# A change to a kernel

A Trainium2 kernel in raw Bass. Each change is traced through the code before it is run; then its result is given, and at the end why.

## The inputs

From the reference program:

~~~python
D_MODEL = 1024
BATCH = 1
SEQ = 256
DEPTH = 1
HEAD_DIM = 64
MIX_WIDTH = D_MODEL
A_WIDTH = D_MODEL // 4
A_HEADS = A_WIDTH // HEAD_DIM
A_DK = HEAD_DIM
A_DV = HEAD_DIM
B_WIDTH = D_MODEL // 2
B_BLOCKS = B_WIDTH // HEAD_DIM
B_CONV = 4
LRU_C = 8.0
C_WIDTH = MIX_WIDTH - A_WIDTH - B_WIDTH
C_HEADS = C_WIDTH // HEAD_DIM
C_DV = HEAD_DIM
C_DK = C_DV // 2
C_GATE_RANK = 16
C_GATE_NORM = 16.0
CHUNK = 64
D_FF = 2688
FFN_CONV = 3
EPS = 1e-6
F_FLOOR = 1e-20
IN_SIZES = (A_HEADS * A_DK, A_HEADS * A_DK, A_HEADS * A_DV, A_HEADS * A_DV,
            B_WIDTH, B_WIDTH,
            C_HEADS * C_DK, C_HEADS * C_DK, C_WIDTH, C_WIDTH, C_GATE_RANK)
IN_SPLITS = tuple(int(s) for s in np.cumsum(IN_SIZES)[:-1])
IN_COLS = int(sum(IN_SIZES))
DEPTH_2 = 2
BLK = 128
GRID_W = 64
WIN_HEADS = 4
WIN_KV_HEADS = 2
WINDOW = 128
MLA_HEADS = 4
MLA_Q_RANK = 256
MLA_KV_RANK = 128
MLA_NOPE = 64
MLA_ROPE = 32
MLA_V = 64
AX_HEADS = 4
AX_KV_HEADS = 2
DIFF_HEADS = 4
DIFF_QK = 32
def setup_inputs(seed=0):
    out = dict(first_inputs(seed))
    for name, value in second_inputs(seed + 1).items():
        if name != "x":
            out[name + "_2"] = value
    return out
def setup_inputs(seed=0):
    import zlib
    import numpy as np
    out = dict(_drawn_inputs(seed))
    spreads = {}
    factors = {'hgrn_norm': 3.765,
     'rg_b_a': 8.0,
     'rg_b_x': 4.866,
     'gla_b_gate': 4.128,
     'gla_norm': 3.719,
     'win_sink_2': 8.0,
     'mla_q_norm_2': 8.0,
     'mla_kv_norm_2': 8.0,
     'ax_q_norm_2': 8.0,
     'ax_k_norm_2': 8.0,
     'diff_subln_2': 8.0}
    for name, (base, spread) in spreads.items():
        noise = np.random.default_rng([zlib.crc32(name.encode()), seed]).standard_normal(out[name].shape)
        drawn = base * np.exp(spread * noise) if base else spread * noise
        out[name] = jnp.asarray(drawn.astype(out[name].dtype))
    for name, factor in factors.items():
        out[name] = (out[name] * factor).astype(out[name].dtype)
    return out
~~~

## The kernel

This version passes the check below. Parts that the changes do not touch are left out, as marked.

~~~python
from contextlib import ExitStack
import numpy as np
import concourse.bass as bass
from concourse import mybir
from concourse.alu_op_type import AluOpType as ALU
F32 = mybir.dt.float32
BF16 = mybir.dt.bfloat16
I32 = mybir.dt.int32
F32R = mybir.dt.float32r
ACT = mybir.ActivationFunctionType
X = mybir.AxisListType.X
P = 128
S = 256
M = S // P
D = 1024
KD = D // P
HALF = 512
HD = 64
A_Q, A_F, A_I, A_G, B_X, B_G, C_Q, C_K, C_V, C_G, C_LR = 0, 256, 512, 768, 1024, 1536, 2048, 2176, 2304, 2560, 2816
IN1 = 2832
LR_RANK = 16
DFF1 = 2688
FT1 = DFF1 // P
EPS1 = 1e-6
F_FLOOR = 1e-20
LEVELS = [1, 2, 4, 8, 16, 32, 64, 128]
CHUNK = 64
BANK_HEADS = [[(0, 0, 64, 0), (2, 0, 64, 1), (4, 0, 32, 2)],
# ... lines 29 to 31 left out
BANK_SLOT = [0, 3, 6, 7]
LAYERS = 2
IN2 = 2208
WIN_Q, WIN_K, WIN_V = 0, 256, 384
MLA_Q, MLA_KV, MLA_KR = 512, 768, 896
AX_Q, AX_V = 928, 1312
DF_Q, DF_K, DF_V = 1440, 1696, 1952
NOPE, ROPE = 64, 32
# ... lines 40 to 42 left out
ALPHA = float((2 * LAYERS) ** 0.25)
WCOLS = 256
# ... lines 45 to 55 left out
    def angles(pos, dim):
        inv = (np.float32(10000.0) ** (-np.arange(0, dim, 2, dtype=np.float32) / np.float32(dim))).astype(np.float32)
        a = pos.astype(np.float32)[:, None] * inv[None, :]
        return np.cos(a).astype(np.float32), np.sin(a).astype(np.float32)
# ... lines 60 to 76 left out
CONSTS = {"ident": (P, P), "win_bias": (P, M, 4, S), "dif_bias": (P, M, 4, S), "rope": (P, M, 6, 16),
          "masks": (P, 7, P), "keep": (P, 2, 3, S), "lam_init": (LAYERS, 2)}
class Counter:
    def __init__(self, nc, ctx, name):
        self.sem, self.n = ctx.enter_context(nc.semaphore(name)), 0
    def tick(self, ins, by=1):
        ins.then_inc(self.sem, by)
        self.n += by
        return (self, self.n)
def program(nc, A, C, out):
    ctx = ExitStack()
    with ctx:
        def sb(name, shape, dt=F32):
            return ctx.enter_context(nc.sbuf_tensor(name, shape, dt))
        pe, act, dve, pool, sp = nc.tensor, nc.scalar, nc.vector, nc.gpsimd, nc.sync
        bank = [ctx.enter_context(nc.psum_tensor(f"bank{i}", [P, HALF], F32)) for i in range(8)]
        counters = []
        def counter(name):
            counters.append(Counter(nc, ctx, name))
            return counters[-1]
        c_pe, c_act, c_dve, c_pool = (counter(n) for n in ("pe_steps", "act_steps", "dve_steps", "pool_steps"))
        c_gu = [counter(f"gate_up_loaded{i}") for i in range(2)]
        c_dn = [counter(f"down_loaded{i}") for i in range(2)]
        c_gu_hi = [counter(f"gate_up_hi{i}") for i in range(2)]
        c_dn_hi = [counter(f"down_hi{i}") for i in range(2)]
        c_gu_lo = [counter(f"gate_up_split{i}") for i in range(2)]
        c_dn_lo = [counter(f"down_split{i}") for i in range(2)]
        c_gate, c_up, c_down, c_conv, c_gelu, c_prod, c_ahi, c_alo = (counter(n) for n in (
            "gate_done", "up_done", "down_done", "conv_done", "nonlin_done", "product_done", "product_hi", "product_split"))
        c_par = counter("parameters_loaded")
        c_gain = counter("gains_loaded")
        c_gain2, c_row2, c_ln2 = counter("layer_gains_loaded"), counter("layer_rows_loaded"), counter("layer_ln_loaded")
        c_ident = counter("identity_loaded")
        c_uq = counter("mla_weights_loaded")
        c_row = counter("rows_loaded")
        c_lng = counter("ln_rows_loaded")
        c_out = counter("output_stored")
        def need(eng, *marks):
            best = {}
            for c, v in marks:
                best[id(c)] = (c, max(v, best.get(id(c), (c, 0))[1]))
            for c, v in best.values():
                if v > 0:
                    eng.wait_ge(c.sem, v)
        def did(eng, ins):
            return {id(pe): c_pe, id(act): c_act, id(dve): c_dve, id(pool): c_pool}[id(eng)].tick(ins)
        in_flight = []
        def land():
            need(sp, *in_flight)
            in_flight.clear()
        def fresh_counters():
            nc.all_engine_barrier()
            for c in counters:
                if c not in (c_gain, c_row, c_lng):
                    sp.sem_clear(c.sem)
                    c.n = 0
            for c in (*c_gu_lo, *c_dn_lo):
                sp.sem_inc(c.sem, 1)
                c.n = 1
            nc.all_engine_barrier()
            ring_state.update(next=0, staged_free=[[], []], split_free=[[], []], dn_staged_free=[[], []], dn_split_free=[[], []])
            x_ok.clear()
        st_gu = [sb(f"st_gu{i}", [P, KD * WCOLS]) for i in range(2)]
        hi_gu = [sb(f"hi_gu{i}", [P, KD * WCOLS], F32R) for i in range(2)]
        lo_gu = [sb(f"lo_gu{i}", [P, KD * WCOLS], F32R) for i in range(2)]
        st_dn = [sb(f"st_dn{i}", [P, D]) for i in range(2)]
        hi_dn = [sb(f"hi_dn{i}", [P, D], F32R) for i in range(2)]
        lo_dn = [sb(f"lo_dn{i}", [P, D], F32R) for i in range(2)]
        x = sb("x", [P, M, D])
        n = sb("n", [P, M, D])
        xTh = sb("xTh", [P, KD, S], F32R)
        xTl = sb("xTl", [P, KD, S], F32R)
        proj = sb("proj", [P, M, IN2])
        act32 = sb("act32", [P, 2, S])
        actTh = sb("actTh", [P, 2, S], F32R)
        actTl = sb("actTl", [P, 2, S], F32R)
        nonlin = sb("nonlin", [P, 2, S])
        conv = sb("conv", [P, 2, S])
        ident = sb("ident", [P, P])
        zeros = sb("zeros", [P, HALF], BF16)
        rows = sb("rows", [P, P])
        rows2 = sb("rows2", [P, P])
        par1 = sb("par1", [P, 60])
        parc = sb("parc", [P, 4, FT1])
        lnT = sb("lnT", [P, 6, KD])
        gb = sb("gb", [P, 2, D])
        stats = sb("stats", [P, M, 2, 6])
        mv = sb("mv", [P, M, 2])
        ms = sb("ms", [P, M])
        sd = sb("sd", [P, M])
        rs = sb("rs", [P, M])
        nmr = sb("nmr", [P, M])
        gbo = sb("gbo", [P, M, D])
        big = sb("big", [P, 12900])
        class Carve:
            def __init__(self):
                self.at = 0
            def __call__(self, *shape):
                size = int(np.prod(shape))
                v = big[:, self.at:self.at + size]
                self.at += size
                assert self.at <= 12900, self.at
                if len(shape) == 2:
                    v = v.rearrange("p (a b) -> p a b", a=shape[0])
                if len(shape) == 3:
                    v = v.rearrange("p (a b c) -> p a b c", a=shape[0], b=shape[1])
                if len(shape) == 4:
                    v = v.rearrange("p (a b c d) -> p a b c d", a=shape[0], b=shape[1], c=shape[2])
                return v
        def bc(ap, axis, count):
            shape = list(ap.shape)
            shape.insert(axis, count)
            return ap.unsqueeze(axis).to_broadcast(shape)
        def all_partitions(ap1d, width):
            return ap1d.rearrange("(a n) -> a n", a=1).to_broadcast([P, width])
        ring_state = {"next": 0, "staged_free": [[], []], "split_free": [[], []], "dn_staged_free": [[], []], "dn_split_free": [[], []]}
        def mm3(o, lhs, rhs, start, stop, **kw):
            pe.matmul(o, lhs[0], rhs[0], start=start, stop=False, **kw)
            pe.matmul(o, lhs[0], rhs[1], start=False, stop=False, **kw)
            return pe.matmul(o, lhs[1], rhs[0], start=False, stop=stop, **kw)
        def prepare(dram, width=WCOLS, low_by=dve):
            i = ring_state["next"]
            ring_state["next"] = 1 - i
            need(sp, *ring_state["staged_free"][i])
            v = st_gu[i][:, :].rearrange("p (k n) -> p k n", k=KD)
            ld = c_gu[i].tick(sp.dma_start(v[:, :, 0:width], dram.rearrange("(k p) n -> p k n", p=P)), 16)
            hv = hi_gu[i][:, :].rearrange("p (k n) -> p k n", k=KD)
            lv = lo_gu[i][:, :].rearrange("p (k n) -> p k n", k=KD)
            need(act, ld, *ring_state["split_free"][i])
            h = c_gu_hi[i].tick(act.activation(hv[:, :, 0:width], v[:, :, 0:width], ACT.Copy))
            need(low_by, h)
            lo = c_gu_lo[i].tick(low_by.tensor_tensor(lv[:, :, 0:width], v[:, :, 0:width], hv[:, :, 0:width].bitcast(F32), ALU.subtract))
            ring_state["staged_free"][i] = [lo]
            return i, lo, width, hv, lv
# ... lines 211 to 231 left out
            def high(k):
                ps = temps[k % 4] if bias else bank[4 + k % 4][:, 0:S]
                need(act, full_ok[k])
                hi = xTh[:, k, :]
                hi_ok[k] = did(act, act.activation(hi, ps, ACT.Copy, scale=gain(k)) if gain and not bias else act.activation(hi, ps, ACT.Copy))
# ... lines 237 to 260 left out
            def add(m, h):
                xs = x[:, m, h * HALF:(h + 1) * HALF]
                if added:
                    need(dve, added[m], *x_ok)
                    xd[m, h] = did(dve, dve.scalar_tensor_tensor(out=xs, in0=xs, scalar=alpha, in1=bank[2 * m + h][:, :],
                                                                 op0=ALU.mult, op1=ALU.add))
            def statistics(m, h):
                need(dve, *([xd[m, h]] if added else []))
                bn[m, h] = did(dve, dve.bn_stats(stats[:, m, h, :], x[:, m, h * HALF:(h + 1) * HALF]))
# ... lines 270 to 282 left out
            def scales(m, k):
                one = slice(m, m + 1)
                need(dve, k)
                k = did(dve, dve.reciprocal(rs[:, one], sd[:, one]))
                if centred:
                    need(dve, k)
                    k = did(dve, dve.scalar_tensor_tensor(out=nmr[:, one], in0=mv[:, m, 0:1], scalar=-1.0, in1=rs[:, one], op0=ALU.mult, op1=ALU.mult))
                return k
# ... lines 291 to 324 left out
        def update_x(*ready):
            nonlocal x_ok
            need(pool, *ready)
            for m in range(M):
                k = did(pool, pool.tensor_tensor(x[:, m, :], n[:, m, :], gb[:, 0, :], ALU.mult))
                need(pool, k)
                k = did(pool, pool.tensor_tensor(x[:, m, :], x[:, m, :], gb[:, 1, :], ALU.add))
            x_ok = [k]
        def token_chunk(prepared, out_of, ready):
            slot, split, width, hv, lv = prepared
            need(pe, split, *ready)
            ts = []
            for m in range(M):
                ms_ = slice(m * P, (m + 1) * P)
                for k in range(KD):
                    i = mm3(out_of(m), (xTh[:, k, ms_], xTl[:, k, ms_]), (hv[:, k, 0:width], lv[:, k, 0:width]), k == 0, k == KD - 1)
                ts.append(did(pe, i))
            ring_state["split_free"][slot] = [ts[-1]]
            return ts
        def out_product(w_dram, ahead, ready):
            chunks = list(ahead)
            for c in range(D // WCOLS):
                ts = token_chunk(chunks[c], lambda m: bank[2 * m + c // 2][:, (c % 2) * WCOLS:(c % 2 + 1) * WCOLS], ready)
                if c + 2 < D // WCOLS:
                    chunks.append(prepare(w_dram[:, (c + 2) * WCOLS:(c + 3) * WCOLS]))
            return ts
        def gu_view(buf, i):
            return buf[i][:, :].rearrange("p (w k n) -> p w k n", w=2, k=KD)
        def ffn_loads(gate_w, up_w, down_w):
            ring_state["next"] = 0
            for t in range(2):
                need(sp, *ring_state["staged_free"][t])
                for w, dram in ((0, gate_w), (1, up_w)):
                    c_gu[t].tick(sp.dma_start(gu_view(st_gu, t)[:, w], dram(t).rearrange("(k p) n -> p k n", p=P)), 16)
            for t in range(2):
                need(sp, *ring_state["dn_staged_free"][t])
                c_dn[t].tick(sp.dma_start(st_dn[t][:, :], down_w(t)), 16)
        def first_high(t, gu):
            loaded, hi_c, staged, hi, free = (c_gu, c_gu_hi, st_gu, hi_gu, "split_free") if gu else (c_dn, c_dn_hi, st_dn, hi_dn, "dn_split_free")
            need(act, (loaded[t], loaded[t].n), *ring_state[free][t])
            hi_c[t].tick(act.activation(hi[t][:, :], staged[t][:, :], ACT.Copy))
        def first_low(eng, t, gu):
            hi_c, lo_c, staged, hi, lo = (c_gu_hi, c_gu_lo, st_gu, hi_gu, lo_gu) if gu else (c_dn_hi, c_dn_lo, st_dn, hi_dn, lo_dn)
            need(eng, (hi_c[t], hi_c[t].n))
            lo_c[t].tick(eng.tensor_tensor(lo[t][:, :], staged[t][:, :], hi[t][:, :].bitcast(F32), ALU.subtract))
        def ffn_ahead(*weights):
            ffn_loads(*weights)
            for t in range(2):
                first_high(t, True)
                first_low(pool, t, True)
            first_high(0, False)
        def ffn_ahead_rest():
            first_low(dve, 0, False)
            first_high(1, False)
            first_low(dve, 1, False)
        def ffn(gate_w, up_w, down_w, tiles, ready, convolved):
            base = {id(c): c.n for c in counters}
            turns = -(-tiles // 2)
            def at(c, count):
                return base[id(c)] + count
            need(pe, *ready)
            for b in range(4):
                pe.matmul(bank[b][:, :], zeros[:, 0:P], zeros[:, :], start=True, stop=False, skip_group_check=True)
            need(dve, *ready)
            need(act, *ready)
            def split_next(it, t, which):
                if which == "gu":
                    act.wait_ge(c_gu[t].sem, at(c_gu[t], it * 32 + 32))
                    act.wait_ge(c_up.sem, at(c_up, it * 2 + t + 1))
                    act.activation(hi_gu[t][:, :], st_gu[t][:, :], ACT.Copy).then_inc(c_gu_hi[t].sem, 1)
                    dve.wait_ge(c_gu_hi[t].sem, at(c_gu_hi[t], it + 1))
                    dve.tensor_tensor(lo_gu[t][:, :], st_gu[t][:, :], hi_gu[t][:, :].bitcast(F32), ALU.subtract).then_inc(c_gu_lo[t].sem, 1)
                else:
                    act.wait_ge(c_dn[t].sem, at(c_dn[t], it * 16 + 16))
                    act.wait_ge(c_down.sem, at(c_down, it * 2 + t + 1))
                    act.activation(hi_dn[t][:, :], st_dn[t][:, :], ACT.Copy).then_inc(c_dn_hi[t].sem, 1)
                    dve.wait_ge(c_dn_hi[t].sem, at(c_dn_hi[t], it + 1))
                    dve.tensor_tensor(lo_dn[t][:, :], st_dn[t][:, :], hi_dn[t][:, :].bitcast(F32), ALU.subtract).then_inc(c_dn_lo[t].sem, 1)
            summed = []
            def turn(it, here, ahead, last=False):
                for t in range(ahead):
                    sp.wait_ge(c_gu_lo[t].sem, at(c_gu_lo[t], it))
                    for w, dram in ((0, gate_w), (1, up_w)):
                        sp.dma_start(gu_view(st_gu, t)[:, w], dram(it * 2 + (2 + t)).rearrange("(k p) n -> p k n", p=P)).then_inc(c_gu[t].sem, 16)
                for t in range(ahead):
                    sp.wait_ge(c_dn_lo[t].sem, at(c_dn_lo[t], it))
                    sp.dma_start(st_dn[t][:, :], down_w(it * 2 + (2 + t))).then_inc(c_dn[t].sem, 16)
                for t in range(here):
                    g, u = bank[4 + t], bank[6 + t]
                    hv, lv = gu_view(hi_gu, t), gu_view(lo_gu, t)
                    pe.wait_ge(c_gu_lo[t].sem, at(c_gu_lo[t], it))
                    for w, b, c in ((0, g, c_gate), (1, u, c_up)):
                        for k in range(KD):
                            i = mm3(b[:, 0:S], (hv[:, w, k, :], lv[:, w, k, :]), (xTh[:, k, :], xTl[:, k, :]), k == 0, k == KD - 1)
                        i.then_inc(c.sem, 1)
                    act.wait_ge(c_gate.sem, at(c_gate, it * 2 + t + 1))
                    if convolved:
                        tap_at = (lambda tap: parc[:, tap, bass.ds(it * 2 + t, 1)])
                        act.activation(conv[:, t, :], g[:, 0:S], ACT.Identity, scale=tap_at(2), bias=tap_at(3)).then_inc(c_conv.sem, 1)
                        for tap in (1, 0):
                            lag = 2 - tap
                            cs = conv[:, t, lag:S]
# ... lines 427 to 441 left out
                    if t < ahead:
                        split_next(it, t, "gu")
                for t in range(here):
                    pe.wait_ge(c_alo.sem, at(c_alo, it * 2 + t + 1))
                    pe.wait_ge(c_dn_lo[t].sem, at(c_dn_lo[t], it))
                    for m in range(M):
                        for h in range(2):
                            hs = slice(h * HALF, (h + 1) * HALF)
                            ts = slice(m * P, (m + 1) * P)
                            i = mm3(bank[2 * m + h][:, :], (actTh[:, t, ts], actTl[:, t, ts]), (hi_dn[t][:, hs], lo_dn[t][:, hs]),
                                    False, last and t == here - 1, skip_group_check=True)
                        if last and t == here - 1:
                            summed.append(did(pe, i))
                    if not last:
                        i.then_inc(c_down.sem, 1)
                for t in range(ahead):
                    split_next(it, t, "dn")
            act.preload_act_table(ACT.Gelu_apprx_tanh if convolved else ACT.Silu)
            with nc.Fori(0, tiles // 2 - 1) as it:
                turn(it, 2, 2)
            turn(tiles // 2 - 1, 2, tiles % 2, tiles % 2 == 0)
            if tiles % 2:
                turn(tiles // 2, 1, 0, True)
            act.preload_act_table(ACT.Sqrt)
            for t in range(2):
                uses = (tiles + 1 - t) // 2 - 1
                for cs, per in ((c_gu, 32), (c_dn, 16), (c_gu_hi, 1), (c_dn_hi, 1), (c_gu_lo, 1), (c_dn_lo, 1)):
                    cs[t].n += per * uses
            for c, per in ((c_gate, 1), (c_up, 1), (c_gelu, 1), (c_prod, 1), (c_ahi, 1), (c_alo, 1), (c_conv, 3 if convolved else 0)):
                c.n += per * tiles
            c_down.n += tiles - (tiles % 2 or 2)
            t = summed[-1]
            ring_state.update(next=0, staged_free=[[(c_gu_lo[i], c_gu_lo[i].n)] for i in range(2)], split_free=[[t], [t]],
                              dn_staged_free=[[(c_dn_lo[i], c_dn_lo[i].n)] for i in range(2)], dn_split_free=[[t], [t]])
            return summed
        def layer_vectors(l):
            for name, width in (("mla_q_norm_2", 256), ("mla_kv_norm_2", 128), ("ax_q_norm_2", 64), ("ax_k_norm_2", 64),
                                ("diff_subln_2", 64), ("win_sink_2", 4)):
                c_gain2.tick(sp.dma_start(gv[name], all_partitions(A[name][l], width)), 16)
            c_gain2.tick(sp.dma_start(gv["lam"], all_partitions(A["diff_lambda_2"][l].rearrange("a b -> (a b)"), 128)), 16)
            c_gain2.tick(sp.dma_start(gv["init"], all_partitions(C["lam_init"][l], 2)), 16)
            c_row2.tick(sp.dma_start(rows[0:24, :], A["ln_g_2"][l].rearrange("a (k p) -> (a k) p", p=P)), 16)
            c_row2.tick(sp.dma_start(rows[24:48, :], A["ln_b_2"][l].rearrange("a (k p) -> (a k) p", p=P)), 16)
            in_flight.extend([(c_gain2, c_gain2.n), (c_row2, c_row2.n)])
        def swiglu_weights(l, i):
            wgu, wd = A["ffn_w_gu_2"][l, i], A["ffn_w_down_2"][l, i]
            return (lambda j: wgu[:, bass.ds(j * P, P)], lambda j: wgu[:, bass.ds(j * P + DFF2, P)],
                    lambda j: wd[bass.ds(j * P, P), :])
        def layer(l):
            update_x()
            t = did(pe, pe.transpose(bank[4][:, 0:48], rows[0:48, :], ident[0:48, 0:48]))
            need(dve, t)
            ln_ok = did(dve, dve.tensor_copy(lnT[:, :, :].rearrange("p a b -> p (a b)"), bank[4][:, 0:48]))
            need(act, ln_ok)
            def ln_rows(i, free):
                need(sp, *free)
                c_ln2.tick(sp.dma_start(gb[:, 0, :], all_partitions(A["ln_g_2"][l, i], D)), 16)
                return c_ln2.tick(sp.dma_start(gb[:, 1, :], all_partitions(A["ln_b_2"][l, i], D)), 16)
            gb_in = ln_rows(0, x_ok)
            summed = ffn(*swiglu_weights(l, 0), FT2, [ln_ok], False)
            W2 = A["w_in_2"][l]
            starts = list(range(0, IN2, WCOLS))
            def w_in_chunk(c, **kw):
                return prepare(W2[:, starts[c]:min(starts[c] + WCOLS, IN2)], min(WCOLS, IN2 - starts[c]), **kw)
            prepared = [w_in_chunk(0, low_by=pool), w_in_chunk(1, low_by=pool)]
            done = norm(summed, ALPHA, EPS2, True, lambda k: lnT[:, 0, k:k + 1], lambda k: lnT[:, 3, k:k + 1], token_gain=gb_in)
            freed = [list(done), list(done)]
            chunk_ok = []
            for ci, c0 in enumerate(starts):
                width = min(WCOLS, IN2 - c0)
                b0 = 2 * (ci % 2)
                t = token_chunk(prepared[ci], lambda m: bank[b0 + m][:, 0:width], freed[ci % 2])
                need(dve, t[0])
                need(act, t[1])
                k1 = did(dve, dve.tensor_copy(proj[:, 0, c0:c0 + width], bank[b0][:, 0:width]))
                k2_ = did(act, act.activation(proj[:, 1, c0:c0 + width], bank[b0 + 1][:, 0:width], ACT.Copy))
                freed[ci % 2] = [k1, k2_]
                chunk_ok += [k1, k2_]
                if ci + 2 < len(starts):
                    prepared.append(w_in_chunk(ci + 2))
            W2o = A["w_out_2"][l]
            out_ahead = [prepare(W2o[:, c * WCOLS:(c + 1) * WCOLS]) for c in range(2)]
            wuq3 = st_dn[0][:, 0:768].rearrange("p (k n) -> p k n", k=2)
            wukv2 = st_dn[1][:, 0:HALF]
            need(sp, *ring_state["dn_staged_free"][0], *ring_state["dn_staged_free"][1])
            uq_in = c_uq.tick(sp.dma_start(wuq3, A["mla_w_uq_2"][l].rearrange("(k p) n -> p k n", p=P)), 16)
            ukv_in = c_uq.tick(sp.dma_start(wukv2, A["mla_w_ukv_2"][l]), 16)
            gb_in = ln_rows(1, x_ok)
            lp = gv["lam"].rearrange("p (a b) -> p a b", a=4)
            lsum, lexp, lam = small[:, 0, 0:2], small[:, 1, 0:2], small[:, 2, 0:1]
            k = did(dve, dve.tensor_tensor(sq2[:, 0:64].rearrange("p (a b) -> p a b", a=2), lp[:, 0:4:2, :], lp[:, 1:4:2, :], ALU.mult))
            need(dve, k)
            k = did(dve, dve.tensor_reduce(lsum, sq2[:, 0:64].rearrange("p (a b) -> p a b", a=2), X, ALU.add))
            need(act, k)
            k = did(act, act.activation(lexp, lsum, ACT.Exp))
            need(dve, k)
            k = did(dve, dve.tensor_tensor(lam, lexp[:, 0:1], lexp[:, 1:2], ALU.subtract))
            need(dve, k)
            lam_ok = did(dve, dve.tensor_tensor(lam, lam, gv["init"][:, 0:1], ALU.add))
            nsink = small[:, 3, 0:4]
            sink_ok = did(dve, dve.tensor_scalar(nsink, gv["win_sink_2"], -1.0, None, ALU.mult))
            mq = n[:, :, 0:384].rearrange("p m (h d) -> p m h d", d=96)
            mkk = n[:, :, 384:768].rearrange("p m (h d) -> p m h d", d=96)
            mv_ = n[:, :, 768:1024].rearrange("p m (h d) -> p m h d", d=HD)
            hr = hq[:, :, 8:16]
            mark = {}
            tr_free = {6: tuple(done), 7: tuple(done)}
            def sums_of_squares():
                need(act, *chunk_ok)
                for m in range(M):
                    did(act, act.activation(cn[m][:, 0:256], proj[:, m, MLA_Q:MLA_Q + 256], ACT.Square, accum_out=hq[:, m, 0:1]))
                    k = did(act, act.activation(cn[m][:, 256:384], proj[:, m, MLA_KV:MLA_KV + 128], ACT.Square, accum_out=hq[:, m, 1:2]))
                mark["sq"] = k
                for m in range(M):
                    need(dve, (c_dve, c_dve.n))
                    k = did(dve, dve.tensor_tensor(sq2, proj[:, m, AX_Q:AX_Q + 384], proj[:, m, AX_Q:AX_Q + 384], ALU.mult))
                    need(dve, k)
                    k = did(dve, dve.tensor_reduce(hq[:, m, 2:8], sq2.rearrange("p (h d) -> p h d", d=HD), X, ALU.add))
            def rstd():
                need(dve, mark["sq"], (c_dve, c_dve.n))
                did(dve, dve.tensor_scalar(hr[:, :, 0:1], hq[:, :, 0:1], 1.0 / 256, EPS2, ALU.mult, ALU.add))
                did(dve, dve.tensor_scalar(hr[:, :, 1:2], hq[:, :, 1:2], 1.0 / 128, EPS2, ALU.mult, ALU.add))
                k = did(dve, dve.tensor_scalar(hr[:, :, 2:8], hq[:, :, 2:8], 1.0 / HD, EPS2, ALU.mult, ALU.add))
                need(act, k)
                mark["sd"] = did(act, act.activation(hr, hr, ACT.Sqrt))
            def latents():
                need(dve, mark["sd"])
                k = did(dve, dve.reciprocal(hr, hr))
                need(dve, k)
                for m in range(M):
                    did(dve, dve.scalar_tensor_tensor(out=cn[m][:, 0:256], in0=proj[:, m, MLA_Q:MLA_Q + 256], scalar=hr[:, m, 0:1],
                                                      in1=gv["mla_q_norm_2"], op0=ALU.mult, op1=ALU.mult))
                    mark["cn"] = did(dve, dve.scalar_tensor_tensor(out=cn[m][:, 256:384], in0=proj[:, m, MLA_KV:MLA_KV + 128],
                                                                   scalar=hr[:, m, 1:2], in1=gv["mla_kv_norm_2"], op0=ALU.mult, op1=ALU.mult))
            def axial_gains():
                need(pool, *chunk_ok, mark["cn"])
                for m in range(M):
                    axh = proj[:, m, AX_Q:AX_Q + 384].rearrange("p (h d) -> p h d", d=HD)
                    k = did(pool, pool.tensor_tensor(axh, axh, bc(hr[:, m, 2:8], 2, HD), ALU.mult))
                    need(pool, k)
                    did(pool, pool.tensor_tensor(axh[:, 0:4], axh[:, 0:4], bc(gv["ax_q_norm_2"], 1, 4), ALU.mult))
                    did(pool, pool.tensor_tensor(axh[:, 4:6], axh[:, 4:6], bc(gv["ax_k_norm_2"], 1, 2), ALU.mult))
            def latents_T():
                for j in range(3):
                    b = 6 + j % 2
                    need(pe, mark["cn"], *tr_free[b])
                    for m in range(M):
                        i = pe.transpose(bank[b][:, m * P:(m + 1) * P], cn[m][:, j * P:(j + 1) * P], ident[:, :])
                    t = did(pe, i)
                    need(act, t)
                    mark["cT"] = did(act, act.activation(cT[:, j, :], bank[b][:, 0:S], ACT.Copy))
                    tr_free[b] = (mark["cT"],)
            def up_projections(m):
                need(pe, mark["cT"], uq_in, ukv_in, *tr_free[6], *tr_free[7])
                for k_ in range(2):
                    pe.matmul(bank[6][:, 0:384], cT[:, k_, m * P:(m + 1) * P], wuq3[:, k_, :], start=(k_ == 0), stop=(k_ == 1))
                t = did(pe, pe.matmul(bank[7][:, :], cT[:, 2, m * P:(m + 1) * P], wukv2, start=True, stop=True))
                ring_state["dn_staged_free"] = [[t], [t]]
                need(act, t, *x_ok)
# ... lines 601 to 607 left out
            def rotate(m, a, b_, cosv, sinv, heads):
                t1, t2 = (rt[:, m, z, 0:16 * heads].rearrange("p (h d) -> p h d", d=16) for z in range(2))
                cv, sv = bc(cosv, 1, heads), bc(sinv, 1, heads)
                need(pool, (c_pool, c_pool.n))
                did(pool, pool.tensor_tensor(t1, a, sv, ALU.mult))
                k = did(pool, pool.tensor_tensor(t2, b_, sv, ALU.mult))
                need(pool, k)
                did(pool, pool.tensor_tensor(a, a, cv, ALU.mult))
                k = did(pool, pool.tensor_tensor(b_, b_, cv, ALU.mult))
                need(pool, k)
                did(pool, pool.tensor_tensor(a, a, t2, ALU.subtract))
                return did(pool, pool.tensor_tensor(b_, b_, t1, ALU.add))
            def rotations(m):
                rp = rope[:, m, :].rearrange("p (a b) -> p a b", a=6)
                axh = proj[:, m, AX_Q:AX_Q + 384].rearrange("p (h d) -> p h d", d=HD)
                for hf in range(2):
                    mark["ax"] = rotate(m, axh[:, :, 32 * hf:32 * hf + 16], axh[:, :, 32 * hf + 16:32 * hf + 32],
                                        rp[:, 2 + hf, :], rp[:, 4 + hf, :], 6)
                kr = proj[:, m, MLA_KR:MLA_KR + 32].rearrange("p (a b) -> p a b", a=2)
                k = rotate(m, kr[:, 0:1, :], kr[:, 1:2, :], rp[:, 0, :], rp[:, 1, :], 1)
                need(pool, k, mark["up"])
                did(pool, pool.tensor_copy(mkk[:, m, :, 64:96], bc(proj[:, m, MLA_KR:MLA_KR + 32], 1, 4)))
                mark["mla"] = rotate(m, mq[:, m, :, 64:80], mq[:, m, :, 80:96], rp[:, 0, :], rp[:, 1, :], 4)
# ... lines 631 to 634 left out
            def views(kind):
                if kind == "win":
                    return ([(lambda m, h=h: proj[:, m, WIN_Q + h * HD:WIN_Q + (h + 1) * HD]) for h in range(4)],
                            [(lambda m, h=h: proj[:, m, WIN_K + h * HD:WIN_K + (h + 1) * HD]) for h in range(2)], HD)
                if kind == "mla":
                    return ([(lambda m, h=h: mq[:, m, h, :]) for h in range(4)], [(lambda m, h=h: mkk[:, m, h, :]) for h in range(4)], 96)
                if kind == "ax":
                    return ([(lambda m, h=h: proj[:, m, AX_Q + h * HD:AX_Q + (h + 1) * HD]) for h in range(4)],
                            [(lambda m, h=h: proj[:, m, AX_Q + 256 + h * HD:AX_Q + 256 + (h + 1) * HD]) for h in range(2)], HD)
                return ([(lambda m, h=h: proj[:, m, DF_Q + h * HD:DF_Q + (h + 1) * HD]) for h in range(4)],
                        [(lambda m, h=h: proj[:, m, DF_K + h * HD:DF_K + (h + 1) * HD]) for h in range(4)], HD)
# ... lines 646 to 679 left out
            def stage0(u):
# ... lines 681 to 685 left out
                for z in range(2):
# ... lines 687 to 691 left out
                    i = pe.matmul(bank[i2][:, z * S:(z + 1) * S], q_[r0:r0 + dim, qh, m * P:(m + 1) * P], k_[r0:r0 + dim, kh, :],
                                  start=True, stop=True)
                    if kind == "dif" and z == 0:
                        need(pe, did(pe, i))
# ... lines 696 to 710 left out
                else:
                    src = s3
                k = did(dve, dve.tensor_reduce(nm, src, X, ALU.max, negate=True))
                need(dve, k)
                if kind == "win":
# ... lines 716 to 787 left out
            need(act, sink_ok)
            transposes("win")
            for u in range(len(units) + 2):
                if u < len(units):
                    stage0(u)
                    if u + 3 < len(units) and units[u + 3][0] not in ready_t:
                        while pieces and units[u + 3][0] in ("ax", "mla"):
                            pieces.pop(0)()
                        transposes(units[u + 3][0])
                if 1 <= u <= len(units):
                    stage1(u - 1)
                if 2 <= u:
                    o_ok = stage2(u - 2)
                if pieces:
                    pieces.pop(0)()
            need(dve, o_ok)
            for m in range(M):
                d3 = om[m][:, 768:1024]
                need(dve, (c_dve, c_dve.n))
                k = did(dve, dve.tensor_tensor(sq2[:, 0:256], d3, d3, ALU.mult))
                need(dve, k)
                k = did(dve, dve.tensor_reduce(hq[:, m, 0:4], sq2[:, 0:256].rearrange("p (h d) -> p h d", d=HD), X, ALU.add))
            need(dve, k)
            k = did(dve, dve.tensor_scalar(hq[:, :, 0:4], hq[:, :, 0:4], 1.0 / HD, EPS2, ALU.mult, ALU.add))
            need(act, k)
            k = did(act, act.activation(hq[:, :, 0:4], hq[:, :, 0:4], ACT.Sqrt))
            need(dve, k)
            k = did(dve, dve.reciprocal(hq[:, :, 0:4], hq[:, :, 0:4]))
            need(dve, k)
            k = did(dve, dve.tensor_scalar(hq[:, :, 0:4], hq[:, :, 0:4], gv["init"][:, 1:2], None, ALU.mult))
            need(dve, k)
            for m in range(M):
                d3 = om[m][:, 768:1024].rearrange("p (h d) -> p h d", d=HD)
                k = did(dve, dve.tensor_tensor(d3, d3, bc(hq[:, m, 0:4], 2, HD), ALU.mult))
                need(dve, k)
                k = did(dve, dve.tensor_tensor(d3, d3, bc(gv["diff_subln_2"], 1, 4), ALU.mult))
            ct = transpose_tiles(gbo, None, None, [k], extra=(*tr_free[6], *tr_free[7]))
            summed = out_product(W2o, out_ahead, [*ct, *[z for d_ in (bank_s, bank_t) for v in d_.values() for z in v]])
            ffn_ahead(*swiglu_weights(l, 1))
            done = norm(summed, ALPHA, EPS2, True, lambda k: lnT[:, 1, k:k + 1], lambda k: lnT[:, 4, k:k + 1], token_gain=gb_in)
            ffn_ahead_rest()
            need(sp, *ct)
            layer_vectors((l + 1) % LAYERS)
            in_flight.append(ln_rows(2, x_ok))
            summed = ffn(*swiglu_weights(l, 1), FT2, done, False)
            ffn_ahead(*swiglu_weights((l + 1) % LAYERS, 0))
            norm(summed, ALPHA, EPS2, True, lambda k: lnT[:, 2, k:k + 1], lambda k: lnT[:, 5, k:k + 1])
            ffn_ahead_rest()
            land()
        def scatter_rows(dst_rows, at, dram1d, count):
            c_row.tick(pool.dma_start(dst_rows[at:at + count, :], dram1d.rearrange("(a n) -> a n", n=P)), 16)
        ident_in = c_ident.tick(sp.dma_start(ident[:, :], C["ident"]), 16)
        k0 = did(pool, pool.memset(zeros[:, :], 0.0))
        c = Carve()
        o_tok = n
        ig = proj[:, :, 0:D]
        gq, gk, lf = c(3, S), c(3, S), c(3, S)
        cum = c(2, 3, S)
        dd, ee = c(3 * S), c(3 * S)
        sil = big[:, c.at:c.at + 4 * S].rearrange("p (a b) -> p a b", a=4)
        qs = c(2, 3, S)
        ks = c(2, 3, S)
        zf = ks[:, 0, 0:2, :]
        keep_at = c.at
        scoreT = [c(8, P) for _ in range(3)]
        keep = big[:, keep_at:keep_at + 2 * 3 * S].rearrange("p (a b c) -> p a b c", a=2, b=3)
        masks = c(7, P)
        gain_bc = proj[:, 0, 1552:2064].rearrange("p (a b) -> p a b", a=2)
        hsum, hrs = c(M, 8), c(M, 8)
        PARS = [("norm_mix", 8), ("norm_ffn", 8), ("norm_final", 8), ("rg_b_a", 4), ("rg_b_x", 4), ("rg_lambda", 4),
                ("rg_conv_w", 16), ("rg_conv_b", 4), ("gla_b_gate", 1), ("hgrn_lower_bounds", 2)]
        off, at = {}, 0
        for name, count in PARS:
            v = A[name]
            v = v if len(v.shape) == 1 else (v.rearrange("a n -> (a n)") if len(v.shape) == 2 else v.rearrange("a b n -> (a b n)"))
            scatter_rows(rows, at, v, count)
            off[name] = at
            at += count
        n_par = at
        scatter_rows(rows2, 0, A["ffn_conv_w"].rearrange("a b n -> (a b n)"), 3 * FT1)
        scatter_rows(rows2, 3 * FT1, A["ffn_conv_b"].rearrange("a n -> (a n)"), FT1)
        rows_in = (c_row, c_row.n)
        def load_x(m):
            return c_out.tick(sp.dma_start(x[:, m, :], A["x"][0, m * P:(m + 1) * P, :]), 16)
        x_in = [load_x(m) for m in range(M)]
        x_in = [x_in[-1]]
        par_in = []
        par_in.append(c_par.tick(sp.dma_start(masks, C["masks"].bitcast(F32)), 16))
        par_in.append(c_par.tick(sp.dma_start(keep, C["keep"]), 16))
        par_in.append(c_gain.tick(pool.dma_start(gain_bc[:, 0, :], all_partitions(A["hgrn_norm"][0], 256)), 16))
        par_in.append(c_gain.tick(pool.dma_start(gain_bc[:, 1, :], all_partitions(A["gla_norm"][0], 256)), 16))
        need(pe, ident_in, rows_in)
        pe.transpose(bank[0][:, 0:n_par], rows[0:n_par, :], ident[0:n_par, 0:n_par])
        t = did(pe, pe.transpose(bank[0][:, P:P + 4 * FT1], rows2[0:4 * FT1, :], ident[0:4 * FT1, 0:4 * FT1]))
        need(dve, t)
        did(dve, dve.tensor_copy(par1[:, 0:n_par], bank[0][:, 0:n_par]))
        par_ok = did(dve, dve.tensor_copy(parc[:, :, :].rearrange("p a b -> p (a b)"), bank[0][:, P:P + 4 * FT1]))
        def col(name, i=0, count=1):
            return par1[:, off[name] + i:off[name] + i + count]
# ... lines 887 to 891 left out
        W = A["w_in"][0]
        prepared = [prepare(W[:, A_Q:A_Q + 256]), prepare(W[:, A_F:A_F + 256])]
        hT_ok = norm([], 1.0, EPS1, False, lambda k: col("norm_mix", k), None)
        spl = c(4)
        e1 = did(act, act.activation(spl, col("rg_lambda", 0, 4), ACT.Exp, scale=-1.0))
# ... lines 897 to 915 left out
        def xp(b):
            return xpv[:, b // 2, b % 2, :]
# ... lines 918 to 934 left out
        def t_block(chunk, c0, width, b, evacuate):
            slot, split, _, hv, lv = chunk
            need(pe, split)
            need(pe, *t_freed.get(b, ()))
            for k in range(KD):
                i = mm3(bank[b][:, 0:S], (hv[:, k, c0:c0 + P], lv[:, k, c0:c0 + P]), (xTh[:, k, :], xTl[:, k, :]), k == 0, k == KD - 1)
            t = did(pe, i)
            ring_state["split_free"][slot] = [t]
            e = evacuate(bank[b][0:width, 0:S], t)
            t_freed[b] = (e,)
            return t, e
        def copy_by(eng, dst, scale=None):
            def go(src, t):
                need(eng, t)
                if eng is dve:
                    return did(dve, dve.tensor_copy(dst, src) if scale is None else dve.tensor_scalar(dst, src, scale, None, ALU.mult))
                return did(act, act.activation(dst, src, ACT.Copy) if scale is None else act.activation(dst, src, ACT.Copy, scale=scale))
            return go
        need(pe, *hT_ok)
        _, q0 = t_block(prepared[0], 0, P, 4, copy_by(dve, gq[:, 0, :]))
        _, q1 = t_block(prepared[0], P, P, 5, copy_by(act, gq[:, 1, :]))
        prepared.append(prepare(W[:, C_Q:C_Q + 256]))
        _, f0 = t_block(prepared[1], 0, P, 6, copy_by(dve, zf[:, 0, :]))
        _, f1 = t_block(prepared[1], P, P, 7, copy_by(act, zf[:, 1, :]))
        prepared.append(prepare(W[:, C_LR:C_LR + LR_RANK], LR_RANK))
        _, q2 = t_block(prepared[2], 0, P, 4, copy_by(dve, gq[:, 2, :], 32 ** -0.5))
        _, k2 = t_block(prepared[2], P, P, 5, copy_by(act, gk[:, 2, :]))
        _, l0 = t_block(prepared[3], 0, LR_RANK, 6, copy_by(dve, lr[0:LR_RANK, :]))
        rest = [A_I, A_G, C_V, C_G, B_X, B_X + 256, B_G, B_G + 256]
        prepared = [prepare(W[:, c0:c0 + WCOLS]) for c0 in rest[0:2]]
        need(act, f0, f1)
        sg = did(act, act.activation(ee[:, 0:512], zf.rearrange("p a b -> p (a b)"), ACT.Sigmoid))
# ... lines 967 to 974 left out
        need(pe, *t_freed[7])
        t = did(pe, pe.matmul(bank[7][:, 0:S], wup[0:LR_RANK, :], lr[0:LR_RANK, :], start=True, stop=True))
        need(dve, t)
        z2 = dd[:, 0:S]
# ... lines 979 to 998 left out
        for j in range(4):
            b0 = 2 * (j % 2)
            t = token_chunk(prepared[j], lambda m: bank[b0 + m][:, 0:WCOLS], [t_freed[b0]] if b0 in t_freed else [])
            for m in range(M):
                need(act, t[m])
                ig_ok = did(act, act.activation(ig[:, m, j * 256:j * 256 + 256], bank[b0 + m][:, 0:WCOLS], ACT.Copy))
            t_freed[b0] = ig_ok
            prepared.append(prepare(W[:, rest[j + 2]:rest[j + 2] + WCOLS]))
        need(act, zx)
        for j in range(4):
            for z in range(2):
                b = 2 * (j % 2) + z
                dst = xp(b)[:, 3:3 + S] if j < 2 else gbt[:, b, :]
                t, bg = t_block(prepared[4 + j], z * P, P, 4 + b, copy_by(act, dst))
                bx = bg if j < 2 else bx
            if j + 6 < len(rest):
                prepared.append(prepare(W[:, rest[j + 6]:rest[j + 6] + WCOLS]))
        out_ahead = [prepare(A["w_out"][0][:, c0:c0 + WCOLS]) for c0 in (0, WCOLS)]
        need(dve, bx)
# ... lines 1018 to 1024 left out
        for b in range(4):
            pe.matmul(bank[4 + b // 2][:, (b % 2) * S:(b % 2 + 1) * S], wab[:, 0, b, :], xc[:, b, :], start=True, stop=True)
            i = pe.matmul(bank[6 + b // 2][:, (b % 2) * S:(b % 2 + 1) * S], wab[:, 1, b, :], xc[:, b, :], start=True, stop=True)
        t = did(pe, i)
        need(dve, t)
# ... lines 1030 to 1072 left out
        for lev in range(len(LEVELS) + 1):
# ... lines 1074 to 1097 left out
            for kt, qt, dst in pairs:
# ... lines 1099 to 1101 left out
                for r in range(3):
                    for b in range(4):
                        if r < len(BANK_HEADS[b]):
                            head, base, rws, blk = BANK_HEADS[b][r]
                            i = pe.matmul(bank[bs[b]][:, r * P:(r + 1) * P], kk[base:base + rws, blk, kt * P:(kt + 1) * P],
                                          qq[base:base + rws, blk, qt * P:(qt + 1) * P], start=True, stop=True)
                t = did(pe, i)
                need(dve, t)
# ... lines 1110 to 1125 left out
        for m in range(M):
            for b in range(4):
                for r, (head, _, _, _) in enumerate(BANK_HEADS[b]):
# ... lines 1129 to 1131 left out
                    if m:
                        pe.matmul(o, scoreT[2][:, sl, :], ig[:, 0, v0:v0 + HD], start=True, stop=False)
                    i = pe.matmul(o, scoreT[m][:, sl, :], ig[:, m, v0:v0 + HD], start=(m == 0), stop=True)
        t = did(pe, i)
        sq = dd[:, 0:512]
# ... lines 1137 to 1162 left out
        need(pe, k)
        for j, dst in enumerate((0, 1, 6, 7)):
            b = 4 + j
            for m in range(M):
                i = pe.transpose(bank[b][:, m * P:(m + 1) * P], o_tok[:, m, j * P:(j + 1) * P], ident[:, :])
            t = did(pe, i)
            need(act, t)
            k = did(act, act.activation(xTh[:, dst, :], bank[b][:, 0:S], ACT.Copy))
            need(dve, k)
            k = did(dve, dve.tensor_tensor(xTl[:, dst, :], bank[b][:, 0:S], xTh[:, dst, :].bitcast(F32), ALU.subtract))
        summed = out_product(A["w_out"][0], out_ahead, [k, rg_ok])
        c2 = Carve()
        win_bias, dif_bias = c2(M, 4, S), c2(M, 4, S)
        rope = c2(M, 6 * 16)
        qT, kT = c2(4, S), c2(4, S)
        qT2, kT2 = c2(4, S), c2(4, S)
        cT = c2(3, S)
        pb = c2(2, 512)
        ptb = c2(2, 512)
        small = c2(16, 8)
        sq2 = c2(384)
        cn = [t_[:, :, :].rearrange("p a b -> p (a b)")[:, 0:384] for t_ in (conv, nonlin)]
        rt = act32[:, :, :].rearrange("p a b -> p (a b)")[:, 0:384].rearrange("p (a b c) -> p a b c", a=M, b=2)
        gains = c2(256 + 128 + 64 + 64 + 64 + 4 + 128 + 2)
        hq = c2(M, 16)
        SCALE_A, SCALE_B, SCALE_C, SCALE_D = HD ** -0.5, (NOPE + ROPE) ** -0.5, HD ** -0.5, 32 ** -0.5
        gv, at = {}, 0
        for name, width in (("mla_q_norm_2", 256), ("mla_kv_norm_2", 128), ("ax_q_norm_2", 64), ("ax_k_norm_2", 64),
                            ("diff_subln_2", 64), ("win_sink_2", 4), ("lam", 128), ("init", 2)):
            gv[name] = gains[:, at:at + width]
            at += width
        Wg, Wv, Wd = A["ffn_w_gate"][0], A["ffn_w_val"][0], A["ffn_w_down"][0]
        geglu = (lambda j: Wg[:, bass.ds(j * P, P)], lambda j: Wv[:, bass.ds(j * P, P)], lambda j: Wd[bass.ds(j * P, P), :])
        ffn_ahead(*geglu)
        hT_ok = norm(summed, 1.0, EPS1, False, lambda k: col("norm_ffn", k), None)
        ffn_ahead_rest()
        need(pool, *hT_ok)
        zb = did(pool, pool.memset(gb[:, 1, :], 0.0))
        need(sp, *hT_ok)
        c_par.tick(sp.dma_start(win_bias, C["win_bias"]), 16)
        c_par.tick(sp.dma_start(dif_bias, C["dif_bias"]), 16)
        c_par.tick(sp.dma_start(rope, C["rope"].rearrange("p m a b -> p m (a b)")), 16)
        in_flight.append(c_par.tick(sp.dma_start(gb[:, 0, :], all_partitions(A["norm_final"], D)), 16))
        layer_vectors(0)
        summed = ffn(*geglu, FT1, hT_ok, True)
        ffn_ahead(*swiglu_weights(0, 0))
        norm(summed, 1.0, EPS1, False, lambda k: col("norm_final", k), None)
        ffn_ahead_rest()
        land()
        with nc.Fori(0, LAYERS) as l:
            fresh_counters()
            layer(l)
        gb_in, n_ok = (c_ln2, c_ln2.n), [(c_act, c_act.n), (c_dve, c_dve.n)]
        for m in range(M):
            for h in range(2):
                e = pool if (m, h) == (1, 1) else dve
                part = (slice(None), m, slice(h * HALF, (h + 1) * HALF))
                need(e, gb_in, *n_ok)
                k = did(e, e.tensor_tensor(x[part], n[part], gb[:, 0, h * HALF:(h + 1) * HALF], ALU.mult))
                need(e, k)
                k = did(e, e.tensor_tensor(x[part], x[part], gb[:, 1, h * HALF:(h + 1) * HALF], ALU.add))
                need(sp, k)
                t = c_out.tick(sp.dma_start(out[0, m * P:(m + 1) * P, h * HALF:(h + 1) * HALF], x[part]), 16)
        need(sp, t)
_INS = ["x", "norm_mix", "w_in", "hgrn_lower_bounds", "hgrn_norm", "rg_conv_w", "rg_conv_b", "rg_w_a", "rg_b_a", "rg_w_x",
        "rg_b_x", "rg_lambda", "gla_w_gate_up", "gla_b_gate", "gla_norm", "w_out", "norm_ffn", "ffn_w_gate", "ffn_w_val",
        "ffn_conv_w", "ffn_conv_b", "ffn_w_down", "norm_final", "w_in_2", "win_sink_2", "mla_q_norm_2", "mla_w_uq_2",
        "mla_kv_norm_2", "mla_w_ukv_2", "ax_q_norm_2", "ax_k_norm_2", "diff_lambda_2", "diff_subln_2", "w_out_2",
        "ffn_w_gu_2", "ffn_w_down_2", "ln_g_2", "ln_b_2"]
def kernel(**inputs):
    import numpy as _np
    import concourse.bacc as _bacc
    from concourse.bass_utils import run_bass_kernel_spmd as _run
    nc = _bacc.Bacc("TRN2", target_bir_lowering=False, num_devices=1)
    arrays, aps, consts = {}, {}, {}
    for name in _INS:
        a = _np.ascontiguousarray(inputs[name])
        arrays[f"in_{name}"] = a
        aps[name] = nc.dram_tensor(f"in_{name}", a.shape, mybir.dt.from_np(a.dtype), kind="ExternalInput").ap()
    for name, a in constants().items():
        arrays[f"const_{name}"] = a
        consts[name] = nc.dram_tensor(f"const_{name}", a.shape, mybir.dt.from_np(a.dtype), kind="ExternalInput").ap()
    out = nc.dram_tensor("out", (1, S, D), F32, kind="ExternalOutput").ap()
    program(nc, aps, consts, out)
    r = _run(nc, [arrays], core_ids=[0])
    return r.results[0]["out"]
~~~

## The check

Each version is built for the chip and then run in the instruction-level simulator with its race detector on. The run must end, and the outputs must be finite and agree with the reference within bounds. A version can fail by a data race, a semaphore race, a deadlock, NaN or inf, wrong values, a read of memory that it has not written, or a refusal by the build. The simulator fills memory that was never written with NaN and refuses most reads of bytes that still belong to an earlier tile.

## Change 1, to the kernel above

~~~diff
--- before.py
+++ after.py
@@ -122,7 +122,7 @@
             return {id(pe): c_pe, id(act): c_act, id(dve): c_dve, id(pool): c_pool}[id(eng)].tick(ins)
         in_flight = []
         def land():
-            need(sp, *in_flight)
+            need(sp, *in_flight, *((c, c.n) for c in (*c_gu, *c_dn)))
             in_flight.clear()
         def fresh_counters():
             nc.all_engine_barrier()
@@ -130,9 +130,8 @@
                 if c not in (c_gain, c_row, c_lng):
                     sp.sem_clear(c.sem)
                     c.n = 0
-            for c in (*c_gu_lo, *c_dn_lo):
-                sp.sem_inc(c.sem, 1)
-                c.n = 1
+            sp.sem_inc(c_gu_lo[0].sem, 1)
+            c_gu_lo[0].n = 1
             nc.all_engine_barrier()
             ring_state.update(next=0, staged_free=[[], []], split_free=[[], []], dn_staged_free=[[], []], dn_split_free=[[], []])
             x_ok.clear()
@@ -369,14 +368,12 @@
             lo_c[t].tick(eng.tensor_tensor(lo[t][:, :], staged[t][:, :], hi[t][:, :].bitcast(F32), ALU.subtract))
         def ffn_ahead(*weights):
             ffn_loads(*weights)
-            for t in range(2):
-                first_high(t, True)
-                first_low(pool, t, True)
-            first_high(0, False)
+            first_high(0, True)
+            first_low(pool, 0, True)
         def ffn_ahead_rest():
-            first_low(dve, 0, False)
-            first_high(1, False)
-            first_low(dve, 1, False)
+            for t, gu in ((1, True), (0, False), (1, False)):
+                first_high(t, gu)
+                first_low(dve, t, gu)
         def ffn(gate_w, up_w, down_w, tiles, ready, convolved):
             base = {id(c): c.n for c in counters}
             turns = -(-tiles // 2)
@@ -489,6 +486,7 @@
                     lambda j: wd[bass.ds(j * P, P), :])
         def layer(l):
             update_x()
+            ffn_ahead_rest()
             t = did(pe, pe.transpose(bank[4][:, 0:48], rows[0:48, :], ident[0:48, 0:48]))
             need(dve, t)
             ln_ok = did(dve, dve.tensor_copy(lnT[:, :, :].rearrange("p a b -> p (a b)"), bank[4][:, 0:48]))
@@ -503,8 +501,9 @@
             starts = list(range(0, IN2, WCOLS))
             def w_in_chunk(c, **kw):
                 return prepare(W2[:, starts[c]:min(starts[c] + WCOLS, IN2)], min(WCOLS, IN2 - starts[c]), **kw)
-            prepared = [w_in_chunk(0, low_by=pool), w_in_chunk(1, low_by=pool)]
+            prepared = [w_in_chunk(0, low_by=pool)]
             done = norm(summed, ALPHA, EPS2, True, lambda k: lnT[:, 0, k:k + 1], lambda k: lnT[:, 3, k:k + 1], token_gain=gb_in)
+            prepared.append(w_in_chunk(1))
             freed = [list(done), list(done)]
             chunk_ok = []
             for ci, c0 in enumerate(starts):
@@ -832,7 +831,6 @@
             summed = ffn(*swiglu_weights(l, 1), FT2, done, False)
             ffn_ahead(*swiglu_weights((l + 1) % LAYERS, 0))
             norm(summed, ALPHA, EPS2, True, lambda k: lnT[:, 2, k:k + 1], lambda k: lnT[:, 5, k:k + 1])
-            ffn_ahead_rest()
             land()
         def scatter_rows(dst_rows, at, dram1d, count):
             c_row.tick(pool.dma_start(dst_rows[at:at + count, :], dram1d.rearrange("(a n) -> a n", n=P)), 16)
@@ -1207,7 +1205,6 @@
         summed = ffn(*geglu, FT1, hT_ok, True)
         ffn_ahead(*swiglu_weights(0, 0))
         norm(summed, 1.0, EPS1, False, lambda k: col("norm_final", k), None)
-        ffn_ahead_rest()
         land()
         with nc.Fori(0, LAYERS) as l:
             fresh_counters()
~~~

### Trace

1. The diff in order.
 - `land`: SP also waits for the totals of `c_gu[0..1]` and `c_dn[0..1]`.
 - `fresh_counters`: only `c_gu_lo[0]` is set to 1 after the clear; `c_gu_lo[1]` and `c_dn_lo[0..1]` stay 0.
 - `ffn_ahead`: all four loads, but only the gate/up slot 0 split (ACT high, Pool low).
 - `ffn_ahead_rest`: splits gate/up slot 1, down 0 and down 1, with lows on DVE.
 - `layer`: calls `ffn_ahead_rest()` after `update_x()`.
 - `w_in` chunk 1 is prepared after `norm`, low half on DVE.
 - `ffn_ahead_rest()` is removed before both `land()` calls.

2. Load completion across the barrier. `first_high` did the only waits for the last prefetch on `c_gu[1]`, `c_dn[0]` and `c_dn[1]` before the clear: `need(act, (loaded[t], loaded[t].n), ...)`. Those now come after `fresh_counters`, where `loaded[t].n` is 0 and `need` emits nothing because of `if v > 0`. Is `st_gu[1]` read before its DMA lands, or `c_gu[1]` cleared under a pending increment? The new `land` puts `(c, c.n) for c in (*c_gu, *c_dn)` on SP, then comes `nc.all_engine_barrier()`, then the clears, then a second barrier, then ACT. The Trainium skill's DMA page says that only the full multiple of 16 means the data has landed. The totals are full: each gate/up slot gets two loads of 16 after the earlier ones, each down slot one. Closed by the SP wait followed by the barrier.

3. Do those totals equal the real increments? For the geglu block, `tiles` is 21, so `tiles // 2 - 1` is 9 trips loading both slots, then `turn(9, 2, 1)` loads slot 0 only. Slot 0 has 10 loads, slot 1 has 9. The bookkeeping has `uses = (21 + 1 - t) // 2 - 1`, which is 10 for t=0 and 9 for t=1, times 32 or 16. They agree, so SP does not wait for a number never reached.

4. Semaphore values in the layer body. After the clear: `c_gu_lo[0]`=1, all others of the six families 0. `ffn_ahead_rest` ticks `c_gu_hi[1]`, `c_gu_lo[1]`, `c_dn_hi[0]`, `c_dn_lo[0]`, `c_dn_hi[1]`, `c_dn_lo[1]` each to 1. Then `base = {id(c): c.n ...}` is taken: every low counter is 1, `c_gu_hi[0]` is 0, the other highs 1.
 - Trip 0: PE waits `c_gu_lo[t] >= 1` and `c_dn_lo[t] >= 1`; each is met only after the first split. SP waits the same 1 before overwriting `st_gu[t]` and `st_dn[t]`. ACT waits `c_gu[t] >= 32` from base 0. DVE waits `c_gu_hi[0] >= 1` but `c_gu_hi[1] >= 2`, and the second high on slot 1 is exactly increment 2.
 - Trip 3: PE waits low 4; DVE waits `c_gu_hi[0] >= 4` and `c_gu_hi[1] >= 5`. Each slot has had three further splits by the start of the trip and one more pending. Correct.
 - Last trip: `cs[t].n += per * uses` adds to the unequal starts and stays consistent.
 The bases differ per counter, and `at` reads each one's own base. Closed.

5. Can one wait be met by the wrong increment? Slot 0's first low is by Pool before the clear, and SP's `sem_inc` stands for it between the barriers. Slot 1's lows come from DVE alone, including `w_in` chunk 1. Highs come only from ACT. At mid-layer, Pool's low of gate/up 0 precedes DVE's next low through the chain low, SP wait, DMA, ACT wait, DVE wait. No ambiguous increment is found.

6. Clearing `c_gu_hi` and the low counters: are their increments finished? The last ones before `land` are ACT's high and Pool's low of slot 0, with no explicit wait by SP. The first barrier stands between them and the clear; the same barrier is what orders the `n` writes of the last `norm` before `update_x()`, whose `need(pool, *ready)` has no marks. The later splits of slots 1, dn0 and dn1 now begin after the second barrier, so the clear of the same trip cannot touch their increments.

7. Overwrite of `hi_gu[1]`, `lo_gu[1]`, `hi_dn`, `lo_dn` at the top of the layer. `split_free` was reset to empty, so ACT waits for no PE mark. The last readers are the matmuls of the second `ffn` in the body (or the geglu one), and `norm` takes `summed` from their completion: `need(dve, added[m], *x_ok)` in the layers. PE's matmuls complete in program order, as the Trainium skill states, and the barriers follow. Closed. In the calls without a reset (geglu and mid-layer), `first_high` still has `*ring_state[free][t]`, and DVE's low runs after the high that made that wait.

8. Queue order and deadlock. In a layer, ACT issues high(gu1), high(dn0), high(dn1) with no waits; DVE issues the three lows, each waiting for one high, then waits for PE's transpose into `bank[4]`; PE issues that transpose unconditionally. ACT's `need(act, ln_ok)` follows its highs. No circle. At mid-layer, both queues finish `norm` before the splits, and `ffn` comes after them. Down staging after the MLA weights: `need(sp, *ring_state["dn_staged_free"][t])` still protects `st_dn` from the load.

9. The `w_in` hunk. After the first `ffn`, `next`=0. Chunk 0 takes slot 0, chunk 1 slot 1; the printed part of `norm` calls no `prepare`. SP waits `c_gu_lo[1]`, ACT waits the load and `split_free[1]` = the last matmul mark, DVE waits the high. `prepared` holds both entries before the loop; at ci=0, chunk 2 reuses slot 0 with `split_free[0]` set by `token_chunk`. The middle and last trips (ci=4, ci=8) alternate as before; chunk 8 is 160 wide. DVE with an F32 minus an F32R bitcast to F32 is the form already used by `prepare`'s default.

10. Left-out lines: part of `norm` is unseen, and so is where `temps` lives. If it shared the split buffers, the moved splits run later than the norm on both ACT and DVE, or after the barrier; nothing printed shows an overlap. No buffer grows, so no space sum is needed.

11. The loop's second trip and end. Body end leaves the loads complete and gate/up 0 split; the pre-loop code leaves the same state, so both trips start alike. After trip 2 the unsplit prefetch is unread. The final reads use `c_ln2`, `c_act` and `c_dve`, which the split counters do not feed, so `n_ok` still covers the last `norm`.

12. Weighing. No fault was followed to a failure. The riskiest new access is ACT's read of `st_gu[1]`, `st_dn[0]` and `st_dn[1]` at the layer top without a wait of its own; `need(sp, *in_flight, *((c, c.n) for c in (*c_gu, *c_dn)))` with the barriers closes it. The counter bases match the new split of work. The forecast is a pass, with the unseen part of `norm` as the residual doubt.

Verdict before the run: it passes the check (chance of passing: 90 in 100).

### Result

The version passed the check.

## Why change 1 passed

A near version failed with a semaphore race:

~~~text
SemaphoreRace: SP (I-2733) clears semaphore 105:gate_up_loaded1 from 480 to 0 but is not ordered after these increments of it, which may then land after it:
  SP (I-2570) (incremented it to 464)
  SP (I-2571) (incremented it to 480)
~~~

From that version to this one:

~~~diff
--- before.py
+++ after.py
@@ -123,5 +123,5 @@
         in_flight = []
         def land():
-            need(sp, *in_flight)
+            need(sp, *in_flight, *((c, c.n) for c in (*c_gu, *c_dn)))
             in_flight.clear()
         def fresh_counters():
~~~

It could most easily have broken at the clear in `fresh_counters`. Before the change, `ffn_ahead` and `ffn_ahead_rest` ran `first_high` for all four prefetched tiles ahead of `land()`, and its `need(act, (loaded[t], loaded[t].n), ...)` waited for each load. The change moves three of those splits past the clear, where `loaded[t].n` is 0 and `need` emits no wait.

The line that replaces them is `need(sp, *in_flight, *((c, c.n) for c in (*c_gu, *c_dn)))`. The near version lacks only that addition. Its message names `gate_up_loaded1`, cleared from 480, with the increments to 464 and 480 unordered.

The code gives the same count before the loop: 8 slot-1 uses of `prepare` make 128, the geglu prefetch 32, nine in-loop loads 288, the layer-0 prefetch 32; together 480. So the unordered pair is that last prefetch, and `nc.all_engine_barrier()` did not order it.

The deciding rule comes from the message: a clear must be ordered after every earlier increment of that semaphore. The Trainium skill's DMA page adds that only the full increment shows that data has landed; the wait on the full total therefore also protects ACT's later reads of `st_gu[1]`, `st_dn[0]` and `st_dn[1]`. Unordered reads in the near version are likely too; its message does not name them.

On a chip. No chip run of this version is shown, and a pass in the simulator leaves that open.

The trace in hindsight. The forecast was right. Step 2 decided it: it saw that the moved `first_high` calls lose their waits because `loaded[t].n` is 0, asked whether `c_gu[1]` is cleared under a pending increment, and closed that with the SP wait in `land`. The near version's message confirms that exact hazard. Step 3's counts hold: 21 tiles, 9 trips, 10 loads for slot 0 and 9 for slot 1. Step 4's unequal bases and step 9's width of 160 also recount correctly.

Step 10 rested on left-out lines of `norm`; the pass settles that doubt for the simulator only. Step 6's reliance on the barrier for engine increments is likewise accepted by the checker.

To carry over. When work that waited for a DMA moves past a semaphore clear, check that some engine still waits for that DMA's full count before the clear, since here the engine barrier alone did not order the DMA's increments.
